# A change to a kernel

A Trainium2 kernel in raw Bass. Each change is traced through the code before it is run; then its result is given, and at the end why.

## The inputs

From the reference program:

~~~python
D_MODEL = 1024
BATCH = 1
SEQ = 512
DEPTH = 2
GRID_W = 64
CTX_LEN = 256
MLA_HEADS = 8
QK_NOPE = 64
QK_ROPE = 32
V_HEAD = 64
Q_LORA = 384
KV_LORA = 256
AXIS_ROPE = QK_ROPE // 2
ROPE_BASE = 10000.0
Q_BLOCK = 128
FNET_GROUPS = 4
FNET_GROUP_W = 64
FNET_W = FNET_GROUPS * FNET_GROUP_W
HYENA_W = 256
HYENA_CONV = 3
FILTER_EMB = 33
FILTER_ORDER = 64
DECAY_TARGET = 1e-2
FAST_DECAY_PCT = 0.3
SLOW_DECAY_PCT = 1.5
MLA_W = MLA_HEADS * V_HEAD
MIX_W = MLA_W + FNET_W + HYENA_W
OFF_Q = 0
OFF_KV = OFF_Q + Q_LORA
OFF_KR = OFF_KV + KV_LORA
OFF_F = OFF_KR + QK_ROPE
OFF_H = OFF_F + FNET_W
IN_W = OFF_H + 3 * HYENA_W
D_FF = 4 * D_MODEL
N_MOD = 6
EPS = 1e-6
N_MIXERS = 2
N_A_LAYERS = (DEPTH + 1) // 2
N_B_LAYERS = DEPTH // 2
HG_EXPAND = 128
HG_HEADS = D_MODEL // HG_EXPAND
HG_KDIM = HG_EXPAND
HG_VDIM = D_MODEL // HG_HEADS
HG_CHUNK = 32
ATT_HEAD_DIM = 128
ATT_HEADS = D_MODEL // ATT_HEAD_DIM
DILATED_GROUPS = ((128, 1), (512, 4), (2048, 16))
ROPE_THETA = 500000.0
def setup_inputs(seed=0):
    out = dict(first_inputs(seed))
    for name, value in second_inputs(seed + 1).items():
        if name != "x":
            out[name + "_2"] = value
    return out
def setup_inputs(seed=0):
    import zlib
    import numpy as np
    out = dict(_drawn_inputs(seed))
    spreads = {}
    factors = {'ctx': 3.389,
     'norm1_g': 2.864,
     'q_norm_g': 8.0,
     'kv_norm_g': 7.142,
     'hy_conv_b': 8.0,
     'hy_b1': 8.0,
     'hy_freq': 8.0,
     'hy_b2': 8.0}
    for name, (base, spread) in spreads.items():
        noise = np.random.default_rng([zlib.crc32(name.encode()), seed]).standard_normal(out[name].shape)
        drawn = base * np.exp(spread * noise) if base else spread * noise
        out[name] = jnp.asarray(drawn.astype(out[name].dtype))
    for name, factor in factors.items():
        out[name] = (out[name] * factor).astype(out[name].dtype)
    return out
~~~

## The kernel

This version passes the check below. Parts that the changes do not touch are left out, as marked.

~~~python
import itertools
import math
from contextlib import ExitStack, contextmanager
import numpy as np
import concourse.bass as bass
from concourse import mybir
F32 = mybir.dt.float32
F32R = mybir.dt.float32r
I32 = mybir.dt.int32
ALU = mybir.AluOpType
ACT = mybir.ActivationFunctionType
AX = mybir.AxisListType.X
P = 128
D = 1024
KD = D // P
LX, LC = 512, 256
T = LX + LC
X_COLS, C_COLS = (0, LX), (LX, T)
# ... lines 19 to 28 left out
HY = 256
# ... lines 30 to 36 left out
HALVES = ((0, LX // 2), (LX // 2, LX))
UNIT = 256
RING = 2
SLOT = KD * UNIT
# ... lines 41 to 48 left out
    def __init__(self, nc, name, step=1):
        self.sem = nc.alloc_semaphore(name)
        self.step, self.start, self.sent = step, 0, 0
        self.turn = None
# ... lines 53 to 56 left out
    def at(self, n):
        value = (self.start + n) * self.step
        return value if self.turn is None else value + self.turn[0] * (self.turn[1] * self.step)
# ... lines 60 to 65 left out
class Signals:
    def __init__(self, nc):
        self.named, self.spare = {}, {1: {}, 16: {}}
        self.made, self.used = 0, set()
        def signal(key, name, step=1):
            self.named[key] = Signal(nc, name, step)
            return self.named[key]
        self.weights = [Signal(nc, f"weights_landed_{s}", 16) for s in range(RING)]
        self.w_hi = signal("w_hi", "weights_high_parts")
        self.w_lo = signal("w_lo", "weights_low_parts")
# ... lines 76 to 102 left out
        self.scores = signal("scores", "scores_ready")
        self.masked = signal("masked", "scores_masked")
        self.maxed = signal("maxed", "max_ready")
        self.exped = signal("exped", "exp_ready")
        self.recip = signal("recip", "reciprocal_ready")
        self.probs = signal("probs", "probs_ready")
        self.turned = signal("turned", "probs_transposed")
        self.probs_t = signal("probs_t", "transposed_probs_stored")
# ... lines 111 to 116 stand in the diff
    def landing(self, name):
        return self.called(name, 16)
    def called(self, name, step):
        if name not in self.named:
            spare = self.spare[step]
# ... lines 122 to 132 left out
        before = list(self.named)
# ... lines 134 to 142 left out
        before = {s: s.start for s in self.all()}
# ... lines 144 to 157 left out
    def __init__(self, ctx, nc, name, shape):
        self.hi = ctx.enter_context(nc.sbuf_tensor(name + "_hi", shape, F32R))
        self.lo = ctx.enter_context(nc.sbuf_tensor(name + "_lo", shape, F32R))
        self.parts = (self.hi, self.lo)
class SplitAt:
    def __init__(self, nc, name, shape, at):
        size = 4 * shape[1] * shape[2]
        self.hi = nc.alloc_sbuf_tensor_at(name + "_hi", shape, F32R, offset=at)
        self.lo = nc.alloc_sbuf_tensor_at(name + "_lo", shape, F32R, offset=at + size)
        self.parts = (self.hi, self.lo)
class SplitApart:
    def __init__(self, nc, name, shape, hi_at, lo_at):
        self.hi = nc.alloc_sbuf_tensor_at(name + "_hi", shape, F32R, offset=hi_at)
        self.lo = nc.alloc_sbuf_tensor_at(name + "_lo", shape, F32R, offset=lo_at)
        self.parts = (self.hi, self.lo)
class Side:
    def __init__(self, w, s, c0, n, bias):
        self.w, self.s, self.c0, self.n, self.bias = w, s, c0, n, bias
class Unit:
    def __init__(self, src, kt, n, jobs):
        self.src, self.kt, self.n, self.jobs = src, kt, n, jobs
    def place(self, slot):
        return slot[:, 0:self.kt * self.n].rearrange("p (k n) -> p k n", k=self.kt)
# ... lines 181 to 183 left out
        to = self.place(slot).rearrange("p k (s n) -> p s k n", s=2)
        return [(to[:, s], src) for s, src in enumerate(self.src)]
class Job:
    def __init__(self, w, a, acts, kt, m, n, engine, evac, kind="keep", hidden=None, dst=None, needs=(),
                 after=(), weights_first=True, square=None, where=None, make=None, taken=None, unit=None,
                 ready=None):
        self.where = where
        self.unit, self.ready = unit, ready or {}
# ... lines 192 to 194 left out
        self.needs, self.after, self.weights_first = needs, after, weights_first
# ... lines 196 to 201 left out
def weave(main, sides):
    ahead = [[next(side, None), side] for side in sides]
    for at in itertools.chain((BEFORE,), main):
# ... lines 205 to 213 left out
    def scalar(self, act):
        yield from ()
    def vector(self, dve):
        yield from ()
    def sync(self, sp):
        yield from ()
    def gpsimd(self, pool):
        yield from ()
class Region:
    def __init__(self, S, M, slots, banks):
        self.S, self.M, self.slots, self.banks = S, M, slots, banks
        self.jobs, self.units, self.sides, self.taken = [], [], [], {}
        self.landed, self.loaded, self.ahead = [0] * RING, M.loaded, 0
        M.loaded = 0
# ... lines 228 to 284 left out
        S, M = self.S, self.M
        for u, unit in enumerate(self.units):
# ... lines 287 to 293 left out
    def products(self, pe, j, k0, k1, base, share, cols=None, ready=None):
        S, M = self.S, self.M
        first = cols is None or cols[0] == 0
# ... lines 297 to 306 left out
        else:
            parts = [j.unit.place(t) for t in j.unit.slot]
        for at in range(k0, 0 if j.make else k1):
# ... lines 310 to 346 left out
        S = self.S
        y, _, g, acc, fresh = j.sums
# ... lines 349 to 365 left out
        act.activation(y, source, ACT.Identity, scale=g, bias=0.0).then_inc(*S["sums_act"].one)
    def add_sums(self, pool, j):
        S = self.S
        y, x, _, acc, fresh = j.sums
# ... lines 370 to 379 left out
    def add_half(self, dve, j):
        S, acc = self.S, j.sums[3]
        parts = slice(0, 1 if j.sums_last else 3)
# ... lines 383 to 393 left out
        S, M = self.S, self.M
# ... lines 395 to 406 left out
        S, M, unit = self.S, self.M, self.units[u]
# ... lines 408 to 413 left out
        S, M = self.S, self.M
# ... lines 415 to 464 left out
        S, M, unit = self.S, self.M, self.units[u]
# ... lines 466 to 469 left out
        S, M, n = self.S, self.M, j.n
        _, dst, fresh = j.square
# ... lines 472 to 484 left out
        S, M = self.S, self.M
# ... lines 486 to 522 left out
    def emit(self, nc, ahead=()):
        self.M.loaded = len(ahead)
# ... lines 525 to 544 left out
class NormThread(Thread):
    SUM_BANK = 7
    def __init__(self, R, src, a, b, width, scale, bias, split, start, squares, limit, gains=0, lag=1):
        self.S, self.M, self.src, self.a, self.b, self.width = R.S, R.M, src, a, b, width
        self.scale, self.bias, self.split, self.start, self.squares = scale, bias, split, start, squares
# ... lines 550 to 552 left out
        self.first, self.batch0 = R.norms, R.norm_batches
# ... lines 554 to 558 left out
    def at(self, step):
        return self.start + min(self.lag + step, self.limit)
    def batch(self, i):
        ks = slice(i * self.kk, (i + 1) * self.kk)
        scr = self.M.scr[i % 2].rearrange("p (k n) -> p k n", k=self.kk)
# ... lines 564 to 567 left out
        S, M, n = self.S, self.M, self.first
# ... lines 569 to 575 left out
    def rstd(self, act, bank, summed, logged, ready, n):
        M, a, b = self.M, self.a, self.b
# ... lines 578 to 581 left out
        act.activation(M.rs[:, a:b], M.rs[:, a:b], ACT.Exp, scale=-0.5).then_inc(*ready.one)
    def scalar(self, act):
        S = self.S
        yield self.at(0)
        act.preload_act_table_set("natural_log_exp_and_others")
        self.rstd(act, self.SUM_BANK, S["norm_sum"], S["norm_ln"], S["norm_rstd"], self.first)
        yield from self.high_parts(act, 0)
    def high_parts(self, act, step, pace=0.5):
        S, a, b = self.S, self.a, self.b
        for i in range(self.n_batches):
            yield self.at(step + int(i * pace))
            ks, scr = self.batch(i)
            at = self.batch0 + i + 1
            act.wait_ge(S["norm_p"].sem, S["norm_p"].at(at))
# ... lines 596 to 602 left out
            act.activation(self.split.hi[:, ks, a:b], scr, ACT.Copy).then_inc(*S["norm_hi"].one)
    def product(self, dve, i):
        S, a, b = self.S, self.a, self.b
        ks, scr = self.batch(i)
        if self.batch0 + i >= 2:
            dve.wait_ge(S["norm_lo"].sem, S["norm_lo"].at(self.batch0 + i - 1))
        dve.tensor_tensor(scr, self.src(ks, a, b), self.spread(), ALU.mult).then_inc(*S["norm_p"].one)
    def vector(self, dve):
        S = self.S
        yield self.at(0)
        dve.wait_ge(S["norm_rstd"].sem, S["norm_rstd"].at(self.first + 1))
        yield from self.low_parts(dve, 0)
    def low_parts(self, dve, step):
        S, a, b = self.S, self.a, self.b
        self.product(dve, 0)
        self.product(dve, 1)
        for i in range(self.n_batches):
            yield self.at(step + i // 2)
            ks, scr = self.batch(i)
            dve.wait_ge(S["norm_hi"].sem, S["norm_hi"].at(self.batch0 + i + 1))
            dve.tensor_tensor(self.split.lo[:, ks, a:b], scr, self.split.hi[:, ks, a:b],
                              ALU.subtract).then_inc(*S["norm_lo"].one)
            if i + 2 < self.n_batches:
                self.product(dve, i + 2)
class ReadyNormThread(NormThread):
    def tensor(self, pe):
# ... lines 629 to 634 stand in the diff
class EntryNormThread(NormThread):
    FIRST_BANK = 6
    def __init__(self, R, sides, residual_at, *args):
        self.sides, self.wides, self.residual_at = sides, R.n_wide, residual_at
        super().__init__(R, *args)
# ... lines 640 to 642 left out
        S, M, n, a, b = self.S, self.M, self.first, self.a, self.b
# ... lines 644 to 656 left out
    def scalar(self, act):
        S, M, a, b = self.S, self.M, self.a, self.b
        n, half = self.first, a // (b - a)
        rs, first = M.rs[:, a:b], M.wide[:, a:b]
# ... lines 661 to 669 left out
        act.activation(rs, rs, ACT.Exp, scale=-0.5).then_inc(*S["norm_rstd"].one)
        act.wait_ge(S["entry_ln"].sem, S["entry_ln"].at(half + 1))
        act.activation(first, first, ACT.Exp, scale=-0.5).then_inc(*S["entry_rstd"].one)
        act.wait_ge(S["entry_gain"].sem, S["entry_gain"].at(1))
        yield from self.high_parts(act, 0)
    def vector(self, dve):
        S, M, a, b = self.S, self.M, self.a, self.b
# ... lines 677 to 679 left out
        dve.wait_ge(S["entry_rstd"].sem, S["entry_rstd"].at(half + 1))
        total, first = M.total[:, a:b], M.wide[:, a:b]
# ... lines 682 to 691 left out
class BorderThread(NormThread):
    SECOND_BANK = 6
    def __init__(self, R, y, last, *args):
        self.y, self.last, self.sums = y, last, R.n_sums
        self.post = R.posts
        R.posts += 1
        super().__init__(R, *args)
    def spread(self):
        return self.M.rs[:, LX:T].unsqueeze(1).to_broadcast([P, self.kk, self.b - self.a])
    def tensor(self, pe):
        S, M, n, a, b = self.S, self.M, self.post, self.a, self.b
        yield self.start + (1.3 if a == 0 or self.last else 2.3)
        pe.wait_ge(S["sums_added"].sem, S["sums_added"].at(self.sums))
        pe.wait_ge(S["norm_ln"].sem, S["norm_ln"].at(self.first))
# ... lines 706 to 716 left out
        S, M, n = self.S, self.M, self.post
# ... lines 718 to 724 left out
        act.activation(t, t, ACT.Ln, scale=1.0 / self.width, bias=M.eps[:, 0:1]).then_inc(*S["post_ln"].one)
        act.wait_ge(S["post_ln"].sem, S["post_ln"].at(n + 1))
        act.activation(t, t, ACT.Exp, scale=-0.5).then_inc(*S["post_rstd"].one)
        yield from self.high_parts(act, 2, 1)
    def mean(self, dve):
        S, M, n, a, b = self.S, self.M, self.post, self.a, self.b
# ... lines 731 to 735 left out
            dve.wait_ge(S["norm_p"].sem, S["norm_p"].at(self.batch0))
# ... lines 737 to 741 left out
    def residual(self, dve, i):
        S, M, n, a, b = self.S, self.M, self.post, self.a, self.b
        ks, scr = self.batch(i)
# ... lines 745 to 750 left out
    def product(self, dve, i):
        S = self.S
        dve.wait_ge(S["post_x"].sem, S["post_x"].at(2 * self.post + i + 1))
        super().product(dve, i)
    def vector(self, dve):
        S, n = self.S, self.post
# ... lines 757 to 769 left out
        for i in range(self.n_batches):
            yield self.at(3 + i)
            ks, scr = self.batch(i)
# ... lines 773 to 777 left out
        self.R, self.S, self.M, self.tok, self.dst, self.border, self.start = R, R.S, R.M, B.tokens, dst, border, start
# ... lines 779 to 790 left out
        S, M = self.S, self.M
# ... lines 792 to 803 left out
        S, M = self.S, self.M
# ... lines 805 to 807 left out
    def scalar(self, act):
        for i in (0, 1, 3):
            yield math.ceil(self.start) + i // 2
            to, src = self.keep(act, i)
            act.activation(to, src, ACT.Copy).then_inc(*self.S["left_by_act"].one)
    def vector(self, dve):
        yield math.ceil(self.start) + 1
        to, src = self.keep(dve, 2)
        dve.tensor_copy(to, src).then_inc(*self.S["left_by_dve"].one)
    def sync(self, sp):
        S = self.S
# ... lines 819 to 826 left out
    def __init__(self, R, blocks, split, lo, hi, start, made=()):
        self.made = made
        self.S, self.blocks, self.split, self.lo, self.hi, self.start = R.S, blocks, split, lo, hi, start
        self.first = R.blocks_split
        R.blocks_split += len(blocks)
        R.sides.append(self)
    def needs(self):
        return {k: [(self.S["block_lo"], self.first + n + 1)] for n, (k, _) in enumerate(self.blocks)}
    def scalar(self, act):
        yield self.start
        for sig, n in self.made:
            act.wait_ge(sig.sem, sig.at(n))
        for k, block in self.blocks:
            act.activation(self.split.hi[:, k, self.lo:self.hi], block, ACT.Copy).then_inc(*self.S["block_hi"].one)
    def vector(self, dve):
        S = self.S
        yield self.start
        for n, (k, block) in enumerate(self.blocks):
            dve.wait_ge(S["block_hi"].sem, S["block_hi"].at(self.first + n + 1))
            dve.tensor_tensor(self.split.lo[:, k, self.lo:self.hi], block, self.split.hi[:, k, self.lo:self.hi],
                              ALU.subtract).then_inc(*S["block_lo"].one)
# ... lines 848 to 850 left out
    def __init__(self, R, plan, sw, sa, start, pitch, gains, lag=2, free=()):
        self.S, self.M, self.plan, self.sw, self.sa = R.S, R.M, plan, sw, sa
        self.gains, self.lag, self.free = gains, lag, free
        self.times, self.done = [start], [0]
        for side, _ in plan:
# ... lines 856 to 859 left out
    def at(self, u, k):
        at = self.times[u] + (self.times[u + 1] - self.times[u]) * k / KD
        for a, b in self.quiet:
            at += b - a if at > a else 0
        return at
# ... lines 865 to 869 left out
        S, n = self.S, 4 * len(self.plan)
# ... lines 871 to 885 left out
        S, M = self.S, self.M
        for u, (side, _) in enumerate(self.plan):
# ... lines 888 to 899 left out
        S, M = self.S, self.M
        for u, (side, _) in enumerate(self.plan):
# ... lines 902 to 922 left out
    def __init__(self, side):
        self.side = side
    def vector(self, dve):
        S, M, sides = self.side.S, self.side.M, self.side
# ... lines 927 to 942 left out
        j.unit = unit
# ... lines 944 to 953 left out
def norm(nc, S, M, src, kt, width, groups, out, scale, bias=None, split=None, k0=0, add=None, summed=None):
    lo, hi = groups[0][0], groups[-1][1]
    w = hi - lo
    sq, rs, tmp = M.sq, M.rs, M.tmp
    with S.stage(nc) as block:
        @block.scalar
        def _(act):
            for k in range(0, kt if summed is None else 0, 2):
                if k >= 2:
                    act.wait_ge(S.summed.sem, S.summed.at(k - 1))
                act.activation(sq[:, 0, 0:w], src(k, lo, hi), ACT.Square).then_inc(*S.sq_act.one)
            act.preload_act_table_set("natural_log_exp_and_others")
            act.wait_ge(S.summed.sem, S.summed.at(kt if summed is None else 1))
# ... lines 967 to 971 left out
            act.activation(rs[:, 0:w], rs[:, 0:w], ACT.Exp, scale=-0.5).then_inc(*S.rstd.one)
            for k in range(kt if add is None else 0):
# ... lines 974 to 981 left out
                if split:
                    act.wait_ge(S.scaled.sem, S.scaled.at(k + 1))
                    act.activation(split.hi[:, k0 + k, lo:hi], M.f[:, k % 2, 0:w], ACT.Copy).then_inc(*S.hi.one)
        @block.vector
        def _(dve):
            def low(k):
                dve.wait_ge(S.hi.sem, S.hi.at(k + 1))
                dve.tensor_tensor(split.lo[:, k0 + k, lo:hi], M.f[:, k % 2, 0:w], split.hi[:, k0 + k, lo:hi],
                                  ALU.subtract).then_inc(*S.lo.one)
            for k in range(1, kt if summed is None else 0, 2):
                if k >= 2:
                    dve.wait_ge(S.summed.sem, S.summed.at(k - 1))
                dve.tensor_tensor(sq[:, 1, 0:w], src(k, lo, hi), src(k, lo, hi), ALU.mult).then_inc(*S.sq_dve.one)
            dve.wait_ge(S.rstd.sem, S.rstd.at(1))
            for k in range(kt):
                if k >= 2:
                    dve.wait_ge(S.scaled.sem, S.scaled.at(k - 1))
                dve.tensor_tensor(tmp[:, k % 2, 0:w], src(k, lo, hi), rs[:, 0:w], ALU.mult).then_inc(*S.normed.one)
# ... lines 1000 to 1037 left out
def px_cut(io, l, c0, jobs=()):
    return cut(io["w_in"][l], 0, D, c0, UNIT, jobs)
def square_cuts(w, jobs_of=lambda c: ()):
    return [cut(w, 0, D, c * UNIT, UNIT, jobs_of(c)) for c in range(D // UNIT)]
def weight_slots(ctx, nc, M, n):
    slots = []
    for _ in range(n):
# ... lines 1045 to 1053 stand in the diff
    out = []
    for c0, blocks in [(512, [4, 5]), (256, [2, 3]), (0, [0, 1]), (OFF_F, [6, 7]), (OFF_H, [8, 9]),
                       (OFF_H + 256, [10, 11]), (OFF_H + 512, [12, 13])]:
        jobs = []
        for g in (C_COLS, X_COLS):
# ... lines 1059 to 1064 left out
def braid(threads):
    ahead = [[next(t, None), t] for t in threads]
    while True:
# ... lines 1068 to 1070 left out
        first = min(live, key=lambda a: a[0])
        first[0] = next(first[1], None)
def run_braided(nc, S, threads):
    with S.stage(nc, own=True) as block:
# ... lines 1075 to 1090 left out
    def __init__(self, M):
        self.M, self.owner, self.taken = M, {}, []
# ... lines 1093 to 1099 left out
class MixerBuffers:
    def __init__(self, nc, S, M, io, l, base):
        self.nc, self.S, self.M, self.io, self.l = nc, S, M, io, l
# ... lines 1103 to 1105 left out
        def sb(name, shape, kb):
            return nc.alloc_sbuf_tensor_at(f"{name}{l}", shape, F32, offset=base + int(1024 * kb))
# ... lines 1108 to 1122 left out
    def tables(self, side, nt):
        def sb(name, shape, kb):
            return self.nc.alloc_sbuf_tensor_at(f"{name}{self.l}{side}", shape, F32, offset=self.base + int(1024 * kb))
        return sb
MIX_KB = 99.5
# ... lines 1128 to 1131 left out
    def __init__(self, R, M, io, last_reader=None):
        self.S, self.M, self.io, self.last_reader = R.S, M, io, last_reader
        R.sides.append(self)
    def sync(self, sp):
        S, M = self.S, self.M
# ... lines 1137 to 1142 left out
class FourierThread(Thread):
    def __init__(self, X, sb, lo, length, banks, t_in, t_ch, t_tok, before=None):
        self.X, self.lo, self.length, self.nt, self.banks = X, lo, length, length // P, banks
        self.t_in, self.t_ch, self.t_tok, self.before = t_in, t_ch, t_tok, before
# ... lines 1147 to 1152 left out
        at = (np_ + 1) * wide
# ... lines 1154 to 1158 left out
    def sync(self, sp):
        X, S = self.X, self.X.S
        if self.before:
            yield self.t_in
            sp.dma_start(self.tok[:, :], X.io[f"fnet_fold_{self.length}"])\
                .then_inc(*S.landing("token_table_landed").one)
    def parts(self, t):
        return (0, 1) if t < self.nt // 2 else ((0, 2) if t == self.nt // 2 else (1, 2))
    def tensor(self, pe):
        X, S, M, nt = self.X, self.X.S, self.X.M, self.nt
# ... lines 1169 to 1198 left out
        S, M, n, h = self.X.S, self.X.M, self.length, self.half
# ... lines 1200 to 1225 left out
    def __init__(self, X, t_kv, t_q):
        self.X, self.t_kv, self.t_q = X, t_kv, t_q
        groups = [X_COLS] if X.last else [X_COLS, C_COLS]
        M = X.M
        self.parts = [(3, 2, KV_LORA, [X_COLS, C_COLS], lambda i: M.f[:, i, :], (4, 5), M.rs[:, :], "kv_norm_g"),
                      (0, 3, Q_LORA, groups, lambda i: X.q_squares[:, i, :], (6, 7), M.sq[:, 0, :], "q_norm_g")]
# ... lines 1232 to 1275 left out
    def __init__(self, X, t_in, start):
        self.X, self.t_in, self.start = X, t_in, start
# ... lines 1278 to 1298 left out
    def scalar(self, act):
        X, S, M = self.X, self.X.S, self.X.M
        for t in range(T // P):
            yield self.start + 1.8 * (t + 1)
            act.wait_ge(S["values_acc"].sem, S["values_acc"].at(t + 1))
            act.activation(X.v[:, t, :], M.ps[:, self.BANKS[t % 4], :], ACT.Copy).then_inc(*S["values_kept"].one)
class KeyRopeThread(Thread):
    BANK = 6
    def __init__(self, X, t_in, start):
        self.X, self.t_in, self.start = X, t_in, start
    def sync(self, sp):
# ... lines 1310 to 1312 left out
        tables = X.io["rope_tables"]
# ... lines 1314 to 1340 left out
    def __init__(self, X, start):
        self.X, self.start = X, start
# ... lines 1343 to 1440 left out
    def __init__(self, X, t_in):
        self.X, self.t_in = X, t_in
    def sync(self, sp):
        X, S = self.X, self.X.S
        yield self.t_in
        for k in range(3):
            src = X.io["w_uq"][X.l][k * P:(k + 1) * P, :].rearrange("p (h n) -> p h n", n=QK)
            sp.dma_start(X.wq[:, k, :, 0:QK], src).then_inc(*S.landing("w_uq_landed").one)
# ... lines 1449 to 1459 left out
class AttendThread(Thread):
    T_BANK, Y_BANKS = 4, (6, 7)
    def __init__(self, X, start, width):
        self.X, self.start, self.width = X, start, width
        self.units = []
        for h in range(HEADS):
            self.units += [(h, i * 2 * P, 0, T) for i in range(2)] + ([] if X.last else [(h, LX, LX, LC)])
        self.n_items, self.y_bank = 2 * len(self.units), []
        self.t_ps = X.flat[:, self.T_BANK * 512:self.T_BANK * 512 + T]
    def at(self, n, inside):
        return self.start + n * self.width / 2 + inside
# ... lines 1471 to 1549 left out
    def place(self, u):
        h, q0, _, _ = self.units[u]
        r = h % 2 * VDIM
        return r, self.X.M.p[r:r + VDIM, 10 + h // 2, q0:q0 + 2 * P]
# ... lines 1554 to 1600 left out
class HyenaThread(Thread):
# ... lines 1602 to 1631 left out
    def tensor(self, pe):
        X, S, M, nt, length = self.X, self.X.S, self.X.M, self.nt, self.length
# ... lines 1634 to 1740 left out
    def __init__(self, X, units, start, after=None):
        self.X, self.units, self.start, self.after = X, units, start, after
# ... lines 1743 to 1751 left out
class SplitAheadThread(Thread):
    def __init__(self, X, unit, slot, h, blocks, weights_at):
        self.X, self.unit, self.slot, self.h, self.blocks, self.weights_at = X, unit, slot, h, blocks, weights_at
        self.w = LX if X.last else T
        self.mixes = 2 if X.last else 4
        self.projections = 16 if X.last else 20
# ... lines 1758 to 1789 left out
    def vector(self, dve):
        X, S = self.X, self.X.S
        done = False
        for n, (k, _, at) in enumerate(self.blocks):
# ... lines 1794 to 1802 left out
            dve.tensor_tensor(self.h.lo[:, k, 0:self.w], self.block(k), self.h.hi[:, k, 0:self.w],
                              ALU.subtract).then_inc(*S["ahead_lo"].one)
# ... lines 1805 to 1808 left out
def mixers(nc, S, M, io, l, h, slot):
    with ExitStack() as ctx:
        base = (nc.sbuf_base + 31) // 32 * 32
        ctx.enter_context(nc.sbuf_tensor(f"mixer_slab{l}", [P, int(MIX_KB * 256)], F32))
# ... lines 1813 to 1817 left out
        tables = X.tables("x", LX // P)
# ... lines 1819 to 1850 left out
class NetworkBuffers:
    def __init__(self, nc, M):
# ... lines 1853 to 1864 left out
        scr = self.at("second_scr", [P, 2, 1024], 128)
# ... lines 1866 to 1875 left out
    def kb(self, n):
        return self.base + int(1024 * n)
    def at(self, name, shape, n, dtype=F32):
        return self.nc.alloc_sbuf_tensor_at(name, shape, dtype, offset=self.kb(n))
SIDES_IN, SIDES_LATE = range(4, 10), range(10, 12)
SIDE_PITCH = 5.4, 5.2
def first_layer(nc, S, M, io, l, B=None):
    last = l == DEPTH - 1
    groups = [X_COLS, C_COLS]
    outer = [X_COLS] if last else groups
    side = lambda a: 0 if a < LX else 1
    x = lambda k, a, b: M.x[:, k, a:b]
    with ExitStack() as ctx:
        if l == 0:
            with ExitStack() as inner:
                h = Split(inner, nc, f"h{l}", [P, KD, T])
# ... lines 1892 to 1902 stand in the diff
                        if n == 0:
                            mine[0].ready = thread.needs()
                        R.add(*on(unit, mine))
                for unit, jobs in units[2:]:
                    R.add(*on(unit, jobs))
# ... lines 1908 to 1915 left out
    else:
        kb = lambda n: M.base + int(1024 * n)
# ... lines 1918 to 1921 left out
    first, second = (C_COLS, X_COLS) if l == 0 else ((0, LX // 2), (LX // 2, LX))
# ... lines 1923 to 2048 left out
    def __init__(self, R, B, io, start, free):
        self.S, self.M, self.B, self.io, self.start, self.free = R.S, R.M, B, io, start, free
        R.sides.append(self)
# ... lines 2052 to 2084 left out
    def scalar(self, act):
        S, M = self.S, self.M
        ang = [self.B.angles[:, i, :] for i in range(4)]
        yield self.start + 3
        act.wait_ge(S["angles"].sem, S["angles"].at(1))
        act.activation(M.rot[0], ang[2].rearrange("p (a n) -> p a n", a=2), ACT.Sin).then_inc(*S["rotary"].one)
        act.activation(ang[3], ang[0], ACT.Sin).then_inc(*S["sines"].one)
class RecurrenceThread(Thread):
    N_CHUNKS = LX // CHUNK
    def __init__(self, R, B, n, jobs, mix, tail):
        self.R, self.S, self.M, self.B, self.n, self.jobs, self.mix, self.tail = R, R.S, R.M, B, n, jobs, mix, tail
        self.former = [R.taken[b] for b in range(3, BANKS) if n == 0 and b in R.taken]
        self.norms = R.norms
        R.sides.append(self)
# ... lines 2099 to 2286 left out
class RecurrenceBuffers:
    def __init__(self, nc, M, at):
# ... lines 2289 to 2292 left out
        f, sq = (t[:, :, :].rearrange("p a b -> p (a b)") for t in (M.f, M.sq))
# ... lines 2294 to 2339 left out
    def at(self, u, inside=0):
        ends = self.following if self.following else [self.ends[-1]] * self.STEPS
        return ends[u] + (0 if self.following else inside)
# ... lines 2343 to 2433 left out
    def __init__(self, R, B, n, ends, k_jobs, split, low_unit):
        super().__init__(R, B, n, ends, k_jobs, None)
        self.split, self.low_unit, self.end = split, low_unit, ends[-1]
        self.first = R.blocks_split
        R.blocks_split += KD
        R.later.add(low_unit)
# ... lines 2440 to 2538 left out
    def __init__(self, attended):
        self.attended = attended
    def vector(self, dve):
        for i in range(self.attended.ITEMS):
            yield self.attended.at(i)
            self.attended.normalise(dve, i)
class RotaryThread(Thread):
    def __init__(self, attended, third_slot_read):
        self.attended, self.third_slot_read = attended, third_slot_read
# ... lines 2548 to 2575 left out
    def __init__(self, R, dst, src, start):
        self.R, self.dst, self.src, self.start, self.batches = R, dst, src, start, R.norm_batches
        R.sides.append(self)
    def sync(self, sp):
        S = self.R.S
        yield self.start
        sp.wait_ge(S["norm_lo"].sem, S["norm_lo"].at(self.batches))
        sp.dma_start(self.dst, self.src).then_inc(*S.landed.one)
class DilatedBuffers:
    def __init__(self, nc, at, v_at, mask_at, rot_at):
        def sb(name, shape, offset):
            return nc.alloc_sbuf_tensor_at("d_" + name, shape, F32, offset=offset)
# ... lines 2588 to 2659 left out
def second_network(nc, S, M, io, R, B, entered):
# ... lines 2661 to 2680 left out
    def late(units, split, kt, evac, half, gain):
# ... lines 2682 to 2684 left out
    def output(l, units, split, ready, banks):
# ... lines 2686 to 2703 left out
        first = border(HALVES[0], at, gain + 1, mod)
# ... lines 2705 to 2793 left out
class Memory:
    def __init__(self, nc, ctx):
        def sb(name, shape, dt=F32):
            return ctx.enter_context(nc.sbuf_tensor(name, shape, dt))
# ... lines 2798 to 2860 left out
    def sync(self, sp):
        yield -6
        sp.dma_start(self.X.M.ident[:, :], self.X.io["ident"]).then_inc(*self.X.S.landing("identity_landed").one)
        yield -3
        self.fetch(sp, self.pieces[:self.half])
    def scalar(self, act):
        S, M = self.X.S, self.X.M
        yield -3
        self.fetch(act, self.pieces[self.half:])
        yield -2
        act.wait_ge(S["vectors_turned"].sem, S["vectors_turned"].at(1))
        act.activation(M.vec[:, :], M.ps[:, self.BANK, 0:N_ROWS], ACT.Copy).then_inc(*S["vectors"].one)
# ... lines 2873 to 2895 left out
class ModulationThread(Thread):
# ... lines 2897 to 2899 left out
    def __init__(self, X, rows, start, pitch, n):
        self.X, self.rows, self.start, self.pitch, self.n = X, rows, start, pitch, n
    def at(self, u):
        return self.start + u * self.pitch
    def sync(self, sp):
        X, S = self.X, self.X.S
        for u in range(2 * self.n):
# ... lines 2907 to 2910 left out
            sp.dma_start(X.wm[:, u % self.SLOTS, :, :],
                         cut(X.io["w_mod"][0], half * D // 2, (half + 1) * D // 2, j * self.WIDE, self.WIDE).src)\
                .then_inc(*S.landing(f"modulation_weights_{u % self.SLOTS}").one)
    def scalar(self, act):
# ... lines 2915 to 2921 left out
        act.activation(X.cond_wide[:, :, 0:2], M.cond[:, :, 0:2], ACT.Copy).then_inc(*S["condition"].one)
        for j in range(self.n):
# ... lines 2924 to 2927 left out
            act.activation(self.rows, M.ps[:, self.SUM_BANK, :], ACT.Copy).then_inc(*S["modulation_row"].one)
# ... lines 2929 to 2969 left out
class EntryRootThread(Thread):
    BANKS = (2, 3)
    def __init__(self, X, start):
        self.X, self.start = X, start
    def tensor(self, pe):
        X, S, M = self.X, self.X.S, self.X.M
        yield self.start
        pe.wait_ge(S["tokens_summed"].sem, S["tokens_summed"].at(T // P))
# ... lines 2978 to 2981 left out
    def scalar(self, act):
        S, M = self.X.S, self.X.M
        yield self.start + 1
        act.preload_act_table_set("natural_log_exp_and_others")
        act.wait_ge(S["entry_sum"].sem, S["entry_sum"].at(1))
        for bank, (a, b) in zip(self.BANKS, (X_COLS, C_COLS)):
# ... lines 2988 to 2994 stand in the diff
    def vector(self, dve):
        S, M, lb = self.X.S, self.X.M, self.lb
        yield self.start
        dve.wait_ge(S["vectors"].sem, S["vectors"].at(1))
        dve.tensor_copy(M.hgain[:, :], M.col("hgrn_norm_g_2", n=KD))
        b = M.col("hgrn_lower_bounds_2", n=KD)
        dve.tensor_tensor(lb[:, 0, :], b, b, ALU.subtract).then_inc(*S["lower_shifted"].one)
# ... lines 3002 to 3007 left out
    def scalar(self, act):
        S, lb = self.X.S, self.lb
        yield self.start + 1
        act.wait_ge(S["lower_shifted"].sem, S["lower_shifted"].at(1))
        act.activation(lb[:, 1, :], lb[:, 0, :], ACT.Exp).then_inc(*S["lower_exp"].one)
class EnterThread(Thread):
    BANKS = (2, 3)
    def __init__(self, X, start, pitch):
        self.X, self.start, self.pitch = X, start, pitch
        M = X.M
        self.tok = [t[:, :, :].rearrange("p a n -> p (a n)")[:, 0:D] for t in (M.f, M.sq)]
    def sync(self, sp):
        X, S = self.X, self.X.S
        for t in range(T // P):
# ... lines 3022 to 3025 left out
            sp.dma_start(self.tok[t % 2], src).then_inc(*S.landing(f"tokens_landed_{t % 2}").one)
    def tensor(self, pe):
        X, S, M = self.X, self.X.S, self.X.M
        for t in range(T // P):
            yield self.start + t * self.pitch if t else -2.5
            landed = S.landing(f"tokens_landed_{t % 2}")
            if t == 0:
                pe.wait_ge(S.landing("identity_landed").sem, S.landing("identity_landed").at(1))
# ... lines 3034 to 3043 left out
    def vector(self, dve):
        X, S, M = self.X, self.X.S, self.X.M
        for t in range(T // P):
            yield self.start + t * self.pitch + 2
            dve.wait_ge(S["tokens_squared"].sem, S["tokens_squared"].at(t + 1))
            dve.tensor_reduce(M.ssum[:, t * P:(t + 1) * P], self.square(t).rearrange("p k n -> p n k"), AX, ALU.add)\
                .then_inc(*S["tokens_summed"].one)
    def scalar(self, act):
        X, S, M = self.X, self.X.S, self.X.M
        for t in range(T // P):
# ... lines 3054 to 3060 left out
            if t >= 2:
                act.wait_ge(S["tokens_summed"].sem, S["tokens_summed"].at(t - 1))
            act.activation(self.square(t), M.x[:, :, t * P:(t + 1) * P], ACT.Square)\
                .then_inc(*S["tokens_squared"].one)
class FilterTables:
    def __init__(self, nc, ctx, S, io, length):
# ... lines 3067 to 3069 left out
        self.emb, self.decay = sb("emb", [EMB, length]), sb("decay", [P, nt, 2 * HY])
        self.tk = sb("tk", [P, nt, 2, length // 2])
        self.emb_landed, self.landed = S.landing(f"filter_emb_{length}"), S.landing(f"filter_tables_{length}")
    def fetch(self, sp, first):
        n = self.length
        if first:
            sp.dma_start(self.emb[:, :], self.io[f"hy_emb_{n}"]).then_inc(*self.emb_landed.one)
        else:
# ... lines 3078 to 3091 stand in the diff
        self.half_sums = [self.mag[:, i, :].rearrange("p (c n) -> p c n", c=2) for i in range(2)]
        S = X.S
        self.made = {k: S[f"filter{i}_{k}"] for k in ("pe", "ang", "red", "sin", "filt", "abs", "sum", "half", "inv",
                                                       "dft", "scaled", "kf")}
    def t_f(self, f):
# ... lines 3097 to 3100 left out
    def sync(self, sp):
        X, S, T_ = self.X, self.X.S, self.tables
        weights = S.landing(f"filter{self.i}_weights")
        yield max(self.start - 20, -2.5)
        for to, name in ((self.w1, "hy_w1"), (self.w2, "hy_w2"), (self.w3, "hy_w3")):
            sp.dma_start(to[:, :], X.io[name][self.l]).then_inc(*weights.one)
        if self.fetches:
            T_.fetch(sp, True)
            yield self.start - 8
# ... lines 3110 to 3116 stand in the diff
        weights = S.landing(f"filter{self.i}_weights")
        yield self.start
        pe.wait_ge(weights.sem, weights.at(3))
        pe.wait_ge(T_.emb_landed.sem, T_.emb_landed.at(1))
        X.banks.claim(pe, b, (made["ang"], 1))
        pe.matmul(M.ps[0:ORDER, b, 0:n], self.w1[:, :], T_.emb[:, :], start=True, stop=True).then_inc(*made["pe"].one)
# ... lines 3123 to 3141 left out
        for f in range(nt):
            yield self.t_f(f)
            if f == 0:
                pe.wait_ge(T_.landed.sem, T_.landed.at(2))
                self.wait(pe, "filt", nt)
# ... lines 3147 to 3155 left out
    def scalar(self, act):
        T_ = self.tables
# ... lines 3158 to 3161 left out
        for t in range(T_.nt):
            yield self.start + 20 + 2 * t
            self.wait(act, "filt", t + 1)
            act.activation(self.mag[:, t, :], self.filt[:, t, :], ACT.Abs).then_inc(*self.made["abs"].one)
    def vector(self, dve):
        X, S, M, T_, made, step = self.X, self.X.S, self.X.M, self.tables, self.made, self.X.S.dve
# ... lines 3168 to 3179 left out
        for t in range(nt):
            yield self.start + 19 + 2 * t
            if t == 0:
                dve.wait_ge(T_.landed.sem, T_.landed.at(2))
# ... lines 3184 to 3188 left out
            dve.tensor_tensor(self.pm[:, t, 1, :], bwd, fwd, ALU.subtract).then_inc(*made["filt"].one)
# ... lines 3190 to 3197 left out
        for f in range(nt):
# ... lines 3199 to 3203 left out
            if side:
                self.wait(dve, "scaled", f + 1)
                dve.tensor_tensor(self.kf[:, pair, :, :], self.half_sums[0], self.half_sums[1], ALU.add)
                dve.tensor_tensor(self.kf[:, nt // 2 + pair, :, :], self.half_sums[0], self.half_sums[1], ALU.subtract)\
                    .then_inc(*made["kf"].one)
# ... lines 3209 to 3222 stand in the diff
        X = Opening(S, M, io)
        X.wm = ctx.enter_context(nc.sbuf_tensor("wm", [P, ModulationThread.SLOTS, KD // 2, ModulationThread.WIDE], F32))
        rows = ctx.enter_context(nc.sbuf_tensor("rows", [P, 4, P], F32))
        mod_rows = rows[:, :, :].rearrange("p a b -> p (a b)")
        X.cond_wide = ctx.enter_context(nc.sbuf_tensor("cond_wide", [P, KD, 32], F32))
        X.side_choice = ctx.enter_context(nc.sbuf_tensor("side_choice", [P, 2], F32))
        lb = ctx.enter_context(nc.sbuf_tensor("lb", [P, 4, KD], F32))
# ... lines 3230 to 3246 stand in the diff
    with ExitStack() as ctx:
        M = Memory(nc, ctx)
        opening(nc, S, M, io)
        M.base = (nc.sbuf_base + 31) // 32 * 32
        M.slab = M.base + 1024 * SLAB_KB
        M.p = nc.alloc_sbuf_tensor_at("p", [P, 14, T], F32, offset=M.slab)
# ... lines 3253 to 3259 left out
def tables():
# ... lines 3261 to 3342 left out
~~~

## The check

Each version is built for the chip and then run in the instruction-level simulator with its race detector on. The run must end, and the outputs must be finite and agree with the reference within bounds. A version can fail by a data race, a semaphore race, a deadlock, NaN or inf, wrong values, a read of memory that it has not written, or a refusal by the build. The simulator fills memory that was never written with NaN and refuses most reads of bytes that still belong to an earlier tile. The race detector takes semaphore waits and drains, with what follows from them, as order. Queue order serves between TensorE's matmuls and transposes, except in the row-tile case below; on another engine it does not order a compute instruction's write after an earlier compute instruction's read, whatever the distance. It also counts as data races, when nothing orders them, two engines on one PSUM bank and 32-partition quadrant, reads included; two matmuls from different row tiles of one tiling mode into one bank and quadrant; and two Pool instructions in which different Q7 cores both read or both write the same 16 partitions, the cores being counted from each operand's start partition. A wait on an engine's compute instruction covers its earlier compute instructions. Most reads of SBUF or PSUM bytes last written under another tensor's name are refused, padding included.

## Change 1, to the kernel above

~~~diff
--- before.py
+++ after.py
@@ -111,6 +111,7 @@
         self.mixed = signal("mixed", "values_mixed")
         self.stored = signal("stored", "heads_stored")
         self.out = signal("out", "output_stored", 16)
+        self.filters_stored = signal("filters_stored", "late_filters_stored", 16)
         self.nc = nc
     def __getitem__(self, name):
         return self.called(name, 1)
@@ -629,6 +630,11 @@
         yield from ()
     def scalar(self, act):
         yield from self.high_parts(act, 0)
+    def product(self, dve, i):
+        if self.first or i >= 2:
+            super().product(dve, i)
+        else:
+            dve.engine_nop().then_inc(*self.S["norm_p"].one)
     def vector(self, dve):
         yield self.at(0) if self.first else BEFORE
         yield from self.low_parts(dve, 0)
@@ -1045,9 +1051,11 @@
         pair = Split(ctx, nc, f"w{M.fresh()}", [P, SLOT])
         slots.append(pair.parts)
     return slots
-def w_in_units(io, M, h, l):
+def w_in_units(io, M, h, l, S=None):
     def keep(e, acc, b, g):
         m = QK if b == 5 else P
+        if S and (b, g) == (8, C_COLS):
+            e.wait_ge(S.filters_stored.sem, S.filters_stored.at(0))
         if b % 2 or l == 0:
             return e.activation(M.p[0:m, b, g[0]:g[1]], acc, ACT.Copy)
         return e.tensor_copy(M.p[0:m, b, g[0]:g[1]], acc)
@@ -1892,11 +1900,13 @@
                 sw = inner.enter_context(nc.sbuf_tensor("side_w", [P, 2, 2, SideThread.WIDE], F32))
                 sa = inner.enter_context(nc.sbuf_tensor("side_a", [P, 2, 2, SideThread.WIDE], F32))
                 M.scr = [t[:, :, :].rearrange("p a n -> p (a n)")[:, 0:1024] for t in (M.f, M.sq)]
-                R = Region(S, M, weight_slots(inner, nc, M, 2), range(5))
+                assert nc.sbuf_base <= M.base + 1024 * 64
+                R = Region(S, M, M.first_slots, range(5))
+                R.ahead = 1
                 made = [ReadyNormThread(R, x, a, b, D, lambda k, a: M.gain[:, 0, side(a), k:k + 1],
                                         lambda k, a: M.mod(0, 0, k, side(a)), h, -1 + n, 0, 4 * n, 0, 0)
                         for n, (a, b) in enumerate((C_COLS, X_COLS))]
-                units = w_in_units(io, M, h, l)
+                units = w_in_units(io, M, h, l, S)
                 for g, thread in zip((C_COLS, X_COLS), made):
                     for n, (unit, jobs) in enumerate(units[:2]):
                         mine = [j for j in jobs if j.where[1] == g]
@@ -2988,7 +2998,7 @@
             o = act.activation(M.rs[:, a:b], M.ps[:, bank, 0:b - a], ACT.Ln, scale=1.0 / D, bias=M.eps[:, 0:1])
         o.then_inc(*S["entry_ln"].one)
         act.wait_ge(S["entry_ln"].sem, S["entry_ln"].at(1))
-        act.activation(M.rs[:, 0:T], M.rs[:, 0:T], ACT.Exp, scale=-0.5)
+        act.activation(M.rs[:, 0:T], M.rs[:, 0:T], ACT.Exp, scale=-0.5).then_inc(*S["entry_rstd"].one)
 class LowerThread(Thread):
     def __init__(self, X, lb, start):
         self.X, self.lb, self.start = X, lb, start
@@ -3078,14 +3088,16 @@
             sp.dma_start(self.decay[:, :, :], self.io[f"hy_decay_{n}"]).then_inc(*self.landed.one)
             sp.dma_start(self.tk[:, :, :, :], self.io[f"hy_tk_{n}"]).then_inc(*self.landed.one)
 class FilterThread(Thread):
-    def __init__(self, X, nc, ctx, i, l, tables, fetches, start):
+    def __init__(self, X, nc, ctx, i, l, tables, fetches, start, filt=None):
+        self.late = filt is not None
         self.X, self.i, self.l, self.tables, self.fetches, self.start = X, i, l, tables, fetches, start
         self.bank = (4, 3, 2)[i]
         n, nt = tables.length, tables.nt
         sb = lambda name, shape: ctx.enter_context(nc.sbuf_tensor(f"flt_{name}{i}", shape, F32))
         self.w1, self.w2, self.w3 = sb("w1", [EMB, ORDER]), sb("w2", [ORDER, ORDER]), sb("w3", [ORDER, 2 * HY])
         self.hid, self.kk = sb("hid", [ORDER, 2, n]), sb("kk", [ORDER, n])
-        self.filt, self.mag = sb("filt", [P, nt, 2 * HY]), sb("mag", [P, nt, 2 * HY])
+        self.filt = filt if self.late else sb("filt", [P, nt, 2 * HY])
+        self.mag = sb("mag", [P, nt, 2 * HY])
         self.pm = sb("pm", [P, nt, 2, HY])
         self.inv, self.half = sb("inv", [P, HY]), self.mag[:, 0, 0:HY]
         self.kf = self.filt[:, :, :].rearrange("p t (c n) -> p t c n", c=2)
@@ -3110,7 +3122,8 @@
             T_.fetch(sp, False)
         yield self.t_f(self.tables.nt) + 4
         self.wait(sp, "kf", T_.nt // 2)
-        sp.dma_start(X.M.filters[self.l, T_.length], self.kf).then_inc(*S.landing("filters_stored").one)
+        stored = S.filters_stored if self.late else S.landing("filter0_stored")
+        sp.dma_start(X.M.filters[self.l, T_.length], self.kf).then_inc(*stored.one)
     def tensor(self, pe):
         X, S, M, T_, b = self.X, self.X.S, self.X.M, self.tables, self.bank
         n, nt, made = T_.length, T_.nt, self.made
@@ -3209,14 +3222,40 @@
 class Opening:
     def __init__(self, S, M, io):
         self.S, self.M, self.io, self.banks = S, M, io, BankOwners(M)
-class StoredThread(Thread):
-    def __init__(self, X, at, n):
-        self.X, self.at, self.n = X, at, n
-    def sync(self, sp):
+class FirstWeightsThread(Thread):
+    def __init__(self, X, unit, slot, at):
+        self.X, self.unit, self.slot, self.at = X, unit, slot, at
+    def scalar(self, act):
+        X, S, M = self.X, self.X.S, self.X.M
+        yield self.at[0]
+        stored = S.landing("filter0_stored")
+        act.wait_ge(stored.sem, stored.at(1))
+        act.wait_ge(S.weights[0].sem, S.weights[0].at(1))
+        act.activation(self.unit.place(self.slot[0]), self.unit.place(M.ring[:, 0, :]), ACT.Copy).then_inc(*S.w_hi.one)
+    def vector(self, dve):
+        X, S, M = self.X, self.X.S, self.X.M
+        yield self.at[1]
+        dve.wait_ge(S.w_hi.sem, S.w_hi.at(1))
+        dve.tensor_tensor(self.unit.place(self.slot[1]), self.unit.place(M.ring[:, 0, :]), self.unit.place(self.slot[0]),
+                          ALU.subtract).then_inc(*S.w_lo.one)
+class FirstProductsThread(Thread):
+    def __init__(self, X, at):
+        self.X, self.at = X, at
+    def vector(self, dve):
+        S, M = self.X.S, self.X.M
         yield self.at
-        stored = self.X.S.landing("filters_stored")
-        sp.wait_ge(stored.sem, stored.at(self.n))
+        dve.wait_ge(S["entry_rstd"].sem, S["entry_rstd"].at(1))
+        a, b = C_COLS
+        rs = M.rs[:, a:b].unsqueeze(1).to_broadcast([P, 4, b - a])
+        for i in range(2):
+            dve.tensor_tensor(M.scr[i].rearrange("p (k n) -> p k n", k=4), M.x[:, 4 * i:4 * i + 4, a:b], rs, ALU.mult)
+LATE_KB = (128, 136)
+def first_slots(nc, base):
+    return [SplitApart(nc, f"w_first{i}", [P, SLOT], base + 1024 * a, base + 1024 * (a + 8)).parts
+            for i, a in enumerate((64, 80))]
 def opening(nc, S, M, io):
+    base = (nc.sbuf_base + 31) // 32 * 32
+    M.first_slots = first_slots(nc, base)
     M.filters = {(l, n): nc.dram_tensor(f"filters_{l}_{n}", [P, n // P, 2, HY], F32, kind="Internal").ap()
                  for l, n in ((0, LX), (0, LC), (1, LX))}
     with ExitStack() as ctx:
@@ -3230,17 +3269,24 @@
         squares = M.ring[:, 0, :].rearrange("p (a k n) -> p a k n", a=2, k=KD)
         X.squares = [squares[:, i, :, :] for i in range(2)]
         big, small = (FilterTables(nc, ctx, S, io, n) for n in (LX, LC))
+        units = [px_cut(io, 0, c) for c in (512, 256)]
+        filters = [FilterThread(X, nc, ctx, 0, 0, big, True, 10)]
+        M.scr = [t[:, :, :].rearrange("p a n -> p (a n)")[:, 0:1024] for t in (M.f, M.sq)]
+        late = [nc.alloc_sbuf_tensor_at(f"flt_late{i}", [P, n // P, 2 * HY], F32, offset=base + int(1024 * kb))
+                for i, (n, kb) in enumerate(((LX, LATE_KB[0]), (LC, LATE_KB[1])))]
+        filters.append(FilterThread(X, nc, ctx, 1, 1, big, False, 18, late[0]))
+        filters.append(FilterThread(X, nc, ctx, 2, 0, small, True, 26, late[1]))
+        assert nc.sbuf_base <= base + 1024 * LATE_KB[0], (nc.sbuf_base - base) / 1024
         run_braided(nc, S, [
             VectorThread(X, rows),
             EnterThread(X, 8, 6),
             ModulationThread(X, mod_rows, 14, 6.5, 4),
             LowerThread(X, lb, 1),
             EntryRootThread(X, 52),
-            FilterThread(X, nc, ctx, 0, 0, big, True, 10),
-            FilterThread(X, nc, ctx, 1, 1, big, False, 18),
-            FilterThread(X, nc, ctx, 2, 0, small, True, 26),
-            AheadThread(X, [px_cut(io, 0, c) for c in (512, 256)], 60, (S["tokens_summed"], T // P)),
-            StoredThread(X, 200, 3),
+            *filters,
+            AheadThread(X, units, 60, (S["tokens_summed"], T // P)),
+            FirstWeightsThread(X, units[0], M.first_slots[0], (62, 62)),
+            FirstProductsThread(X, 60.5),
         ])
 def program(nc, io):
     S = Signals(nc)
~~~

### Trace

1. The diff, hunk by hunk.
- `Signals`: new named signal `filters_stored`, step 16.
- `ReadyNormThread.product`: for `first == 0` and `i < 2`, an `engine_nop` increments `norm_p` in place of the product.
- `w_in_units`: at `(8, C_COLS)` the evacuation waits on `filters_stored.at(0)`.
- `first_layer`, l == 0: assert `sbuf_base <= base + 64 KiB`; the slots become `M.first_slots`; `R.ahead = 1`.
- `EntryRootThread`: the `Exp` on `M.rs[:, 0:T]` increments `entry_rstd`.
- `FilterThread`: `filt` may be passed in; filter 0 stores on `filter0_stored`, filters 1 and 2 on `filters_stored`.
- `StoredThread` is removed. `FirstWeightsThread`, `FirstProductsThread` and `first_slots` are added.
- `opening`: `flt_late0` at 128 KiB, `flt_late1` at 136 KiB, `M.scr` set early, a new assert, a new thread list.

2. Addresses, in KiB from `base`. `SLOT` = 8·256 floats = 8 KiB. `w_first0_hi` is 64–72, `w_first0_lo` 72–80, `w_first1` 80–96. `flt_late0` is 4·512·4 B = 8 KiB, so 128–136; `flt_late1` is 4 KiB, so 136–140.

3. The assert in `first_layer`: `h` is 2·8·768·4 = 49152 B = 48 KiB. The sizes of `side_w` and `side_a` depend on `SideThread.WIDE`, which is left out, so the total cannot be formed.

4. Opening's allocations, in order.
- `wm`: 4·WIDE·4 B per slot. `self.rows` takes a whole bank row of 512, which suggests WIDE = 512 and 8 KiB per slot. `SLOTS` is left out.
- `rows` 2048 B, `cond_wide` 1024 B, `side_choice` 8 B, `lb` 128 B: about 3.2 KiB.
- `big`: `emb` 2, `decay` 8, `tk` 4·2·256·4 = 8, so 18 KiB. `small`: 1 + 4 + 2 = 7 KiB.
- Filter 0 starts at 8·SLOTS + 28.2. Inside it: `w1` 0.25, `w2` 0.25, `w3` 2, `hid` 4, `kk` 2, then `filt` at +8.5, `mag` +16.5, `pm` +24.5, `inv` +32.5, end +33.5.
- Filter 1 without `filt` is 25.5 KiB, filter 2 is 0.5 + 2 + 2 + 1 + 4 + 4 + 1 = 14.5 KiB.
- Total 8·SLOTS + 101.7. The assert at 128 holds for SLOTS ≤ 3.

5. What lies under `w_first0` (64–80)? For SLOTS = 3, filter 0 spans 52.2–85.7 and covers it: the end of `filt`, `mag`, the start of `pm`. For SLOTS = 2, filter 0 ends at 77.7, and 77.7–80 holds filter 1's `w1`, `w2`, `w3`. The constant is left out, so both layouts stay open.

6. The ScalarE write of `w_first0_hi` (64–72) waits `filter0_stored.at(1)` = 16. That store follows `self.wait(sp, "kf", 2)`, which follows VectorE's last `kf` instruction, the `scaled` evacuations and the DFT matmuls that read `pm`. All readers of filter 0's buffers lie behind that chain. It also waits `weights[0].at(1)` for the ring contents, fetched by `AheadThread` after `tokens_summed`. Both operands are SBUF, and an F32R output by `ACT.Copy` is the form `high_parts` already writes. The wait on 16 is met by one DMA only.

7. The VectorE write of `w_first0_lo` waits `w_hi.at(1)`, so it inherits step 6. For SLOTS = 2, do filter 1's weight reads precede it? They are TensorE matmuls early in filter 1 (start 18 onward). VectorE waited for those results at times near 37–43, before its instruction at 62, and a wait on an engine's compute instruction covers its earlier compute instructions. The write lands behind those reads.

8. Is there a cycle at time 62? ScalarE blocks on filter 0's store, issued by SyncE at `t_f(4) + 4`. `t_f` is left out. A cycle needs ScalarE or VectorE work placed after 62 that this store waits for, directly or through other work queued ahead of it, which the printed lines do not show.

9. `FirstProductsThread` writes `M.scr[0]` and `M.scr[1]`, the first 1024 floats of `M.f` and `M.sq`. `EnterThread.tok` is the same bytes. Tiles t = 4 and t = 5 are read by TensorE transposes. Chain: those transposes, ScalarE's copies into `M.x`, `tokens_squared`, `tokens_summed.at(6)`, TensorE's `entry_sum`, ScalarE `Ln`, `Exp`, `entry_rstd.at(1)`. VectorE waits on the last, so the write follows the reads, and the reads of `M.x` and `M.rs[:, 512:768]` follow their writes. The shape is 4·256 = 1024 floats per batch, two batches for KD = 8, matching `batch(i)` for `C_COLS`.

10. `entry_rstd` is also used by `EntryNormThread` with `at(half + 1)`. `at` adds `start`, which the stage code advances; those lines are left out. The `at(0)` in `keep` relies on the same rule.

11. `ReadyNormThread` for `C_COLS` (first = 0): two nops increment `norm_p` to 1 and 2; ScalarE waits on them and reads `scr`. The products carry no increment, but they are earlier VectorE instructions, covered by the nop's wait as the check states, and the end of the opening block lies between. For `X_COLS`, `product(0)` waits `norm_lo.at(batch0 - 1)` = 1 and `product(1)` waits for 2, unchanged. The name under which `scr` was written is still `M.f`/`M.sq`.

12. The removed `StoredThread` waited for all three stores before the opening ended. Now filter 0's store is awaited by ScalarE. The two late stores may still be in flight, reading 128–140. `keep` waits `filters_stored.at(0)`, which is 32 once `start` = 2, the full count of both DMAs, so no partial count meets it.

13. Which blocks of `M.p` overlap 128–140? Each block is 3 KiB from `SLAB_KB`, which is left out. With l == 0 every evacuation is on ScalarE (`e.activation`). Write order is blocks 4, 5, 2, 3, 0, 1, 6, 7, then 8 to 13. The first write of block 8 is `(8, C_COLS)`, and it carries the wait, so blocks 8–13 are covered. Blocks 0–7 are safe if `SLAB_KB` + 24 ≤ 128. For 104 the bound is exact, which fits the choice of block 8, but the value is not printed.

14. Later readers of `M.filters` in the mixers follow ScalarE's wait through the end of the region's stage. Slot 1 (80–96) is first written in the region, after the opening block, and `flt_late*` lies above it.

15. `R.ahead = 1`: unit 0 is taken as already split into slot 0, with `w_hi` and `w_lo` counted once in the previous stage. The attribute exists in `Region.__init__`, and `SplitAheadThread` prepares a unit the same way; the lines that consume it are left out. Unit 0 is `px_cut(io, 0, 512)`, equal to the first entry `(512, [4, 5])`, written under the names the matmuls read.

16. Weighing. No printed line shows a certain fault. The possible ones, in order met: a build assert (steps 3, 4), a cycle at 62 (step 8), a race of `M.p` writes against the late stores (step 13), and the counts under `R.ahead` (step 15); each rests on unseen constants. The riskiest new access is the write of `M.p` over `flt_late*`, closed by `e.wait_ge(S.filters_stored.sem, S.filters_stored.at(0))`. The version is expected to pass.

Verdict before the run: it passes the check (chance of passing: 62 in 100).

### Result

The version passed the check. It also gave the right result on a Trainium2 chip.

## Why change 1 passed

A near version read memory that it had not written, or went out of bounds:

~~~text
RuntimeError: Attempt to read data for sbuf tensor w_first0_143072_hi_771 (id: 78) accessed memory that's potentially conflicting with
  - w_first0_206208_hi_51 (line 171, 
~~~

From that version to this one:

~~~diff
--- before.py
+++ after.py
@@ -1902,5 +1902,5 @@
                 M.scr = [t[:, :, :].rearrange("p a n -> p (a n)")[:, 0:1024] for t in (M.f, M.sq)]
                 assert nc.sbuf_base <= M.base + 1024 * 64
-                R = Region(S, M, first_slots(nc, M.base), range(5))
+                R = Region(S, M, M.first_slots, range(5))
                 R.ahead = 1
                 made = [ReadyNormThread(R, x, a, b, D, lambda k, a: M.gain[:, 0, side(a), k:k + 1],
@@ -3252,8 +3252,9 @@
 LATE_KB = (128, 136)
 def first_slots(nc, base):
-    return [SplitApart(nc, f"w_first{i}_{nc.sbuf_base}", [P, SLOT], base + 1024 * a, base + 1024 * (a + 8)).parts
+    return [SplitApart(nc, f"w_first{i}", [P, SLOT], base + 1024 * a, base + 1024 * (a + 8)).parts
             for i, a in enumerate((64, 80))]
 def opening(nc, S, M, io):
     base = (nc.sbuf_base + 31) // 32 * 32
+    M.first_slots = first_slots(nc, base)
     M.filters = {(l, n): nc.dram_tensor(f"filters_{l}_{n}", [P, n // P, 2, HY], F32, kind="Internal").ap()
                  for l, n in ((0, LX), (0, LC), (1, LX))}
@@ -3285,5 +3286,5 @@
             *filters,
             AheadThread(X, units, 60, (S["tokens_summed"], T // P)),
-            FirstWeightsThread(X, units[0], first_slots(nc, base)[0], (62, 62)),
+            FirstWeightsThread(X, units[0], M.first_slots[0], (62, 62)),
             FirstProductsThread(X, 60.5),
         ])
~~~

The easiest place to break is slot 0, which `FirstWeightsThread` fills in `opening` and the region's matmuls read in `first_layer` because of `R.ahead = 1`. The check refuses most reads of bytes last written under another tensor's name. That rule comes from the check.

`M.first_slots = first_slots(nc, base)` allocates the tensors once. Both `FirstWeightsThread(X, units[0], M.first_slots[0], (62, 62))` and `Region(S, M, M.first_slots, range(5))` use them, so writer and reader share `w_first0_hi` and `w_first0_lo`.

The near version called `first_slots` twice, naming the tensors `f"w_first{i}_{nc.sbuf_base}"`. The message shows a read of `w_first0_143072_hi_771` conflicting with `w_first0_206208_hi_51`. The second is likely the opening's tensor, written by ScalarE; the first is likely the region's, whose first access is a matmul read. Both calls place them at `base` + 64 KiB if `M.base` equals `base`, as the shared formula suggests. The bytes would then likely be right on a chip (not run). The passing kernel before the change split unit 0 inside the region, under the names from `weight_slots`.

The other risk, writes of `M.p` while the late stores still read 128–140 KiB, meets `e.wait_ge(S.filters_stored.sem, S.filters_stored.at(0))`; its reach depends on the unprinted `SLAB_KB`.

The trace in hindsight. Step 15 decided it: slot 0 is "written under the names the matmuls read". Step 16 ranked the `M.p` write above that access.

Steps 3, 4, 5, 7, 8, 10, 12, 13 and 15 rested on left-out lines or guesses: both `WIDE` constants, `SLOTS`, `t_f`, `SLAB_KB` = 104, the advance of `start`, the consumers of `R.ahead`. The result settles that both asserts hold, that no cycle forms at 62, that the detector found no race of `M.p` or `w_first0` writes, and that the counts under `R.ahead = 1` agree. It does not give the values of `SLOTS` or `SLAB_KB`.

To carry over. When work moves into an earlier stage and its result lies in tensors made by `alloc_sbuf_tensor_at`, check that writer and later reader hold the same tensor, allocated once; most reads of that result through a second allocation at the same offset, under another name, are refused by the check.
